# A change to a kernel

A Trainium2 kernel in raw Bass. Each change is traced through the code before it is run; then its result is given, and at the end why.

## The inputs

From the reference program:

~~~python
D_MODEL = 1024
BATCH = 1
SEQ = 512
DEPTH = 1
CHUNK = 64
MIX_WIDTH = D_MODEL
ATTN_WIDTH = MIX_WIDTH // 2
ATTN_HEAD_DIM = 64
ATTN_HEADS = ATTN_WIDTH // ATTN_HEAD_DIM
ATTN_KV_HEADS = max(1, ATTN_HEADS // 4)
ATTN_GROUP = ATTN_HEADS // ATTN_KV_HEADS
WINDOW = 128
WIN_CHUNKS = WINDOW // CHUNK
DN_WIDTH = MIX_WIDTH - ATTN_WIDTH
DN_HEAD_DIM = 128
DN_HEADS = DN_WIDTH // DN_HEAD_DIM
DN_CONV_WIDTH = 4
N_EXPERTS = 32
TOP_K = 4
D_FF = D_MODEL
SWIGLU_LIMIT = 7.0
SWIGLU_ALPHA = 1.702
MOE_BLOCK = 128
NORM_EPS = 1e-6
IN_SIZES = (ATTN_HEADS * ATTN_HEAD_DIM, ATTN_KV_HEADS * ATTN_HEAD_DIM, ATTN_KV_HEADS * ATTN_HEAD_DIM,
            DN_WIDTH, DN_WIDTH, DN_WIDTH, DN_WIDTH, DN_HEADS, DN_HEADS)
IN_WIDTH = sum(IN_SIZES)
IN_SPLITS = tuple(int(s) for s in np.cumsum(IN_SIZES)[:-1])
kernel_name = "hybrid_swa_sink_gdn_moe_block"
_drawn_inputs = setup_inputs
def setup_inputs(seed: int = 0) -> dict:
    key = jax.random.key(seed)
    ks = jax.random.split(key, 18)
    f32 = jnp.float32
    L = DEPTH
    nrm = lambda k, s: jax.random.normal(k, s, f32)
    x = nrm(ks[0], (BATCH, SEQ, D_MODEL))
    norm_mix_w = 1.0 + 0.02 * nrm(ks[1], (L, D_MODEL))
    w_in = nrm(ks[2], (L, D_MODEL, IN_WIDTH)) * D_MODEL ** -0.5
    attn_q_norm_w = 1.0 + 0.02 * nrm(ks[3], (L, ATTN_HEAD_DIM))
    attn_k_norm_w = 1.0 + 0.02 * nrm(ks[4], (L, ATTN_HEAD_DIM))
    attn_sinks = 0.5 * nrm(ks[5], (L, ATTN_HEADS))
    dn_conv_w = nrm(ks[6], (L, DN_CONV_WIDTH, 3 * DN_WIDTH)) * DN_CONV_WIDTH ** -0.5
    dn_a_log = jnp.log(jax.random.uniform(ks[7], (L, DN_HEADS), f32, 1.0, 16.0))
    dt = jnp.exp(jax.random.uniform(ks[8], (L, DN_HEADS), f32, math.log(1e-3), math.log(1e-1)))
    dn_dt_bias = dt + jnp.log(-jnp.expm1(-dt))
    dn_out_norm_w = 1.0 + 0.02 * nrm(ks[9], (L, DN_HEAD_DIM))
    w_out = nrm(ks[10], (L, MIX_WIDTH, D_MODEL)) * MIX_WIDTH ** -0.5
    norm_ffn_w = 1.0 + 0.02 * nrm(ks[11], (L, D_MODEL))
    router_w = nrm(ks[12], (L, D_MODEL, N_EXPERTS)) * D_MODEL ** -0.5
    router_b = 0.01 * nrm(ks[13], (L, N_EXPERTS))
    expert_w_gate_up = nrm(ks[14], (L, N_EXPERTS, D_MODEL, 2 * D_FF)) * D_MODEL ** -0.5
    expert_b_gate_up = 0.01 * nrm(ks[15], (L, N_EXPERTS, 2 * D_FF))
    expert_w_down = nrm(ks[16], (L, N_EXPERTS, D_FF, D_MODEL)) * D_FF ** -0.5
    expert_b_down = 0.01 * nrm(ks[17], (L, N_EXPERTS, D_MODEL))
    return {"x": x, "norm_mix_w": norm_mix_w, "w_in": w_in, "attn_q_norm_w": attn_q_norm_w,
            "attn_k_norm_w": attn_k_norm_w, "attn_sinks": attn_sinks, "dn_conv_w": dn_conv_w,
            "dn_a_log": dn_a_log, "dn_dt_bias": dn_dt_bias, "dn_out_norm_w": dn_out_norm_w,
            "w_out": w_out, "norm_ffn_w": norm_ffn_w, "router_w": router_w, "router_b": router_b,
            "expert_w_gate_up": expert_w_gate_up, "expert_b_gate_up": expert_b_gate_up,
            "expert_w_down": expert_w_down, "expert_b_down": expert_b_down}
def setup_inputs(seed=0):
    import zlib
    import numpy as np
    out = dict(_drawn_inputs(seed))
    spreads = {}
    factors = {'attn_q_norm_w': 5.147,
     'attn_k_norm_w': 6.252,
     'attn_sinks': 8.0,
     'expert_b_gate_up': 8.0,
     'expert_b_down': 8.0,
     'dn_out_norm_w': 2.697,
     'router_b': 3.101}
    for name, (base, spread) in spreads.items():
        noise = np.random.default_rng([zlib.crc32(name.encode()), seed]).standard_normal(out[name].shape)
        drawn = base * np.exp(spread * noise) if base else spread * noise
        out[name] = __import__('jax').numpy.asarray(drawn.astype(out[name].dtype))
    for name, factor in factors.items():
        out[name] = (out[name] * factor).astype(out[name].dtype)
    return out
~~~

## The kernel

This version passes the check below. Parts that the changes do not touch are left out, as marked.

~~~python
from contextlib import ExitStack
import numpy as np
import concourse.bass as bass
from concourse import mybir
from concourse.alu_op_type import AluOpType as ALU
ACT = mybir.ActivationFunctionType
AX = mybir.AxisListType
F32 = mybir.dt.float32
I32 = mybir.dt.int32
U32 = mybir.dt.uint32
P = 128
D = 1024
S = 512
NT = S // P
KD = D // P
# ... lines 16 to 20 left out
NE, TOPK = 32, 4
# ... lines 22 to 24 left out
MAXB = S * TOPK // BT + NE
QW = 256
# ... lines 27 to 33 left out
def hybrid_block(nc, x, norm_mix_w, w_in, qn_w, kn_w, sinks, conv_w, a_log, dt_bias, out_norm_w, w_out,
                 norm_ffn_w, router_w, router_b, w_gu, b_gu, w_dn, b_dn, out):
    ctx = ExitStack()
    with ctx:
# ... lines 38 to 40 left out
        def S_(name):
            if name not in sems:
                sems[name] = ctx.enter_context(nc.semaphore(name))
            return sems[name]
        h_d = nc.dram_tensor("h_scratch", (S, D), F32).ap()
        hn_d = nc.dram_tensor("hn_scratch", (S * 4, QW), F32).ap()
        y_d = nc.dram_tensor("y_scratch", (MAXB * BT, D), F32).ap()
        WE = [sb("W0", 24576), sb("W1", 24576)]
        W0, W1 = WE
        GUW = [w[:, 0:16384].rearrange("p (k n) -> p k n", k=KD) for w in WE]
        DNW = [w[:, 16384:24576].rearrange("p (k n) -> p k n", k=KD) for w in WE]
        ident = sb("ident", P)
# ... lines 53 to 58 left out
        BGU = [sb("BGU0", 2 * QW), sb("BGU1", 2 * QW)]
        BDN = [sb("BDN0", QW), sb("BDN1", QW)]
        IDX = sb("IDX", MAXB + 1, U32)
        IDXC = sb("IDXC", 2, U32)
        LASTB = sb("LASTB", NE, I32)
# ... lines 64 to 66 left out
        def small(at, n):
            return SM[:, at:at + n]
# ... lines 69 to 80 left out
        SSH, RSH = small(408, 4), small(412, 4)
# ... lines 82 to 86 left out
        UT = W0[:, 4096:8192].rearrange("p (k n) -> p k n", k=KD)
        SL = [W0[:, 8192 + i * 2080:8192 + i * 2080 + 2080].rearrange("p (k n) -> p k n", k=KD) for i in range(NSL)]
# ... lines 89 to 98 left out
        QTM, KTM, VTM = [W1[:, 2048 * i:2048 * i + 2048].rearrange("p (t h n) -> p t h n", t=NT, h=HD)
                         for i in range(3)]
        OB = W1[:, 0:2048].rearrange("p (t n) -> p t n", t=NT)
        WO0 = W1[:, 2048:6144].rearrange("p (k n) -> p k n", k=4)
        DZ = W1[:, 6144:8224].rearrange("p (t n) -> p t n", t=NT)
        CAT = W1[:, 20480:24576].rearrange("p (k n) -> p k n", k=KD)
        def slot(i, c):
            if c >= 2:
                at = 512 * (2 * i + c - 2)
                return W0[:, at:at + 512]
            n = 2 * i + c
            return W1[:, 8224 + 512 * n:8736 + 512 * n] if n < 23 else W0[:, 22272 + 512 * (n - 23):22784 + 512 * (n - 23)]
        names = ["KH", "KB", "QN", "QE", "KBEG", "KTE", "VB", "KHT", "KBT", "QET", "QNT", "DEC", "LT"]
        B = [{n: slot(i, c) for i, n in enumerate(names)} for c in range(NT)]
        for b in B:
            b.update(INT=b["KH"], CT=b["KB"], P1=b["QN"], USOL=b["QE"], U=b["KHT"], T=b["KBT"], WT=b["QNT"], VN=b["DEC"])
        STATES = [STATE, B[0]["T"]]
        QNB = [W1[:, 8224 + 640 * i:8864 + 640 * i] for i in range(2)]
        PB = [W1[:, 9504 + 512 * i:10016 + 512 * i] for i in range(2)]
        PT = W1[:, 10528:11040]
        SQA = W1[:, 11040:11680]
        NW = W1[:, 11680:12704]
        CWR = W1[0:48, 12704:12832]
# ... lines 122 to 130 stand in the diff
        LG = W0[:, 23584:23712].rearrange("p (t n) -> p t n", t=NT)
        MX8 = W0[:, 23712:23744].rearrange("p (t n) -> p t n", t=NT)
        MI8 = W0[:, 23744:23776].bitcast(U32).rearrange("p (t n) -> p t n", t=NT)
        MIF = W0[:, 23776:23808].rearrange("p (t n) -> p t n", t=NT)
        RT = W0[:, 20480:22272]
        OH = RT[:, 0:512].rearrange("p (t k e) -> p t k e", t=NT, k=TOPK)
        MASK = RT[:, 512:640].rearrange("p (t e) -> p t e", t=NT)
        IO32 = RT[:, 640:672]
        IOM = RT[:, 672:800]
        IOB = RT[:, 800:800 + MAXB + 1]
        ONE32 = RT[:, 900:932]
        STRU = RT[:, 932:1060]
        ONER = RT[:, 1060:1188]
        TOK4 = RT[:, 1188:1192]
# ... lines 145 to 152 left out
        LT_ = W1[:, 20480:24576]
        OHB = LT_[:, 0:512].rearrange("p (i e) -> p i e", e=NE)
# ... lines 155 to 159 left out
        PS = [ctx.enter_context(nc.psum_tensor(f"PS{i}", [P, 512], F32))[:, :] for i in range(4)]
# ... lines 161 to 165 left out
        RANKS = [PS[i][:, 0:NE] for i in (6, 7, 0, 1)]
        GPS, DPS, XPS, ATPS, RPS = PS[0], PS[1][:, 0:QW], PS[2][:, 0:QW], PS[3][:, 0:QW], PS[6][:, 0:P]
        def bc(v, n):
            a = v.shape[1]
            return v.rearrange("p (a o) -> p a o", o=1).to_broadcast([P, a, n])
        def bm(v, a):
            return v.rearrange("p (o n) -> p o n", o=1).to_broadcast([P, a, v.shape[1]])
        def h4(v):
            return v.rearrange("p (h n) -> p h n", h=HD)
        def even(v, lv):
            return v.rearrange("p (h b two s) -> p h b two s", h=HD, two=2, s=LEVELS[lv])[:, :, :, 0, :]
        def compact(v, lv):
            return v[:, 0:HD * P // 2].rearrange("p (h b s) -> p h b s", h=HD, s=LEVELS[lv])
        block = ctx.enter_context(nc.Block())
        def rep(v, n=P):
            return v.partition_broadcast(n)
        NORM_AT = {6: (0,), 7: (1,), 8: (2,), 9: (3, 4), 10: (5, 6, 7)}
# ... lines 183 to 188 stand in the diff
                for half in range(2):
                    sp.dma_start(SKT[64 * half:64 * half + 64, :],
                                sinks.rearrange("(g two) -> two g", two=2)[half].partition_broadcast(64),
                                allow_slow_non_contiguous=True).then_inc(S_("par_in"), 16)
                sp.dma_start(AL, rep(a_log)).then_inc(S_("par_in"), 16)
                sp.dma_start(DTB, rep(dt_bias)).then_inc(S_("par_in"), 16)
                sp.dma_start(ZNW, rep(out_norm_w)).then_inc(S_("par_in"), 16)
                sp.dma_start(CWR, conv_w.rearrange("j (t c) -> (j t) c", c=P)).then_inc(S_("par_in"), 16)
                rest = (MAXB - NE) * BT // P
                sp.wait_ge(S_("zeros"), 1)
                sp.dma_start(y_d[NE * BT:, :].rearrange("(p r) n -> p (r n)", p=P).rearrange("p (a n) -> p a n", n=2 * P),
                            AT[:, :].rearrange("p (o n) -> p o n", o=1).to_broadcast([P, rest * D // (2 * P), 2 * P])).then_inc(S_("y_out"), 16)
            for t in range(NT):
                sp.dma_start(X[:, t, :], x[t * P:(t + 1) * P, :]).then_inc(S_(f"x_in{t}"), 16)
# ... lines 203 to 210 left out
                             w_in.rearrange("(k p) n -> p k n", p=P)[:, :, c0:c0 + w]).then_inc(S_(f"slab_in{n % NSL}"), 16)
                if n == 3:
                    sp.wait_ge(S_("tok_evac"), 3 * NT)
                    for i in range(3):
                        sp.dma_start(AVS[0:64, i, :], AQ[64:P, i, 640:768]).then_inc(S_("avs_in"), 16)
                        sp.dma_start(AVS[64:P, i, :], AQ[0:64, i + 1, 640:768]).then_inc(S_("avs_in"), 16)
            sp.wait_ge(S_("att_out"), NCH)
            wo_v = w_out[512:1024, :].rearrange("(k p) n -> p k n", p=P)
            sp.dma_start(WO1, wo_v).then_inc(S_("wo_in"), 16)
            sp.wait_ge(S_("kq_scaled"), 3 * NT)
            sp.wait_ge(S_("vb_ready"), NT)
            for kv in range(KV):
                sp.dma_start(WO0[kv * 64:kv * 64 + 64, :, :],
# ... lines 224 to 274 stand in the diff
                dn_part(e, p, range(2), through)
                sp.wait_ge(S_("y_free"), e - 1)
                biases(e, p)
            with sp.Fori(1, NE // 2) as r:
                reload(2 * r, 0)
                reload(2 * r + 1, 1)
            through = sp.value_load(LASTB[0:1, NE - 2:NE - 1], min_val=0, max_val=MAXB - 1) + 1
            sp.wait_ge(S_("gu_ps"), through)
            for t in range(NT):
                sp.dma_start(HF[:, t, :], h_d[t * P:(t + 1) * P, :]).then_inc(S_("hf_in"), 16)
            for t in range(NT):
                sp.wait_ge(S_("summed"), t + 1)
                sp.dma_start(out[t * P:(t + 1) * P, :], HF[:, t, :]).then_inc(S_("out_done"), 16)
            sp.wait_ge(S_("out_done"), 16 * NT)
        @block.gpsimd
        def _(g):
            g.memset(AT[:, :], 0.0).then_inc(S_("zeros"), 1)
            g.memset(ident[:, :], 0.0).then_inc(S_("p_a"), 1)
            g.memset(ONES, 1.0).then_inc(S_("ones"), 1)
            for b in BGU + BDN:
# ... lines 295 to 298 left out
            g.affine_select(out=ident[:, :], in_=ident[:, :], compare_op=ALU.not_equal, fill=1.0, base=0,
                            pattern=[[-1, P]], channel_multiplier=1).then_inc(S_("ident"), 1)
# ... lines 301 to 318 left out
            for c in range(NT):
# ... lines 320 to 324 left out
                g.tensor_tensor(h4(b["KTE"]), h4(b["KH"]), bc(EGD[:, hs], P), ALU.mult).then_inc(S_("p_c"), 1)
                g.wait_ge(S_("kq_scaled"), 3 * c + 3)
                g.tensor_tensor(h4(b["QE"]), h4(b["QN"]), bc(EG[:, hs], P), ALU.mult).then_inc(S_("qe_ready"), 1)
                g.tensor_tensor(h4(b["KBEG"]), h4(b["KB"]), bc(EG[:, hs], P), ALU.mult).then_inc(S_("scaled_pool"), 1)
            for c in range(NT):
                g.tensor_tensor(h4(B[c]["VB"]), VTM[:, c, :, :], bc(BETA[:, 4 * c:4 * c + 4], P), ALU.mult).then_inc(S_("vb_ready"), 1)
            g.wait_ge(S_("dn_out"), NT)
            g.iota(PJI, pattern=[[0, 1]], base=0, channel_multiplier=1).then_inc(S_("consts"), 1)
            g.iota(TOK4, pattern=[[512, 4]], base=0, channel_multiplier=4, allow_small_or_imprecise_dtypes=True).then_inc(S_("consts"), 1)
            g.iota(IO32, pattern=[[1, 32]], base=0, channel_multiplier=0, allow_small_or_imprecise_dtypes=True).then_inc(S_("consts"), 1)
            g.iota(IOM.rearrange("p (a b) -> p a b", a=4), pattern=[[0, 4], [1, 32]], base=0, channel_multiplier=0, allow_small_or_imprecise_dtypes=True).then_inc(S_("consts"), 1)
            g.iota(IOB, pattern=[[1, MAXB + 1]], base=0, channel_multiplier=0, allow_small_or_imprecise_dtypes=True).then_inc(S_("consts"), 1)
            g.memset(ONE32, 1.0).then_inc(S_("consts"), 1)
            g.memset(ONER, 1.0).then_inc(S_("consts"), 1)
            g.memset(STRU, 1.0).then_inc(S_("consts"), 1)
            g.wait_ge(S_("consts"), 8)
            g.affine_select(out=STRU, in_=STRU, compare_op=ALU.is_gt, fill=0.0, base=0,
                            pattern=[[1, P]], channel_multiplier=-1).then_inc(S_("consts"), 1)
            g.wait_ge(S_("outproj"), 2 * NT)
            for t in range(NT):
                g.wait_ge(S_("tpos"), t + 1)
                for k in range(TOPK):
                    g.tensor_scalar(T1[:, t, k, :], IOM, TPOS[:, 4 * t + k:4 * t + k + 1], TOK4[:, t:t + 1], ALU.is_equal, ALU.mult).then_inc(S_("t1_ready"), 1)
            g.wait_ge(S_("lists_done"), 1)
            g.wait_ge(S_("hn_out"), 16 * NT)
            nb = g.value_load(LASTB[0:1, NE - 1:NE], min_val=NE - 1, max_val=MAXB - 1) + 1
            def gather(i):
                g.tensor_copy(IDXC[:, 0:1], IDX[:, bass.ds(i, 1)]).then_inc(S_("idx_cur"), 1)
                g.wait_ge(S_("lists_done"), 1)
                g.wait_ge(S_("idx_cur"), i + 1)
                g.indirect_dma_start(out=XG[:, :], out_offset=None, in_=hn_d,
                                     in_offset=bass.IndirectOffsetOnAxis(ap=IDXC[:, 0:1], axis=0)).then_inc(S_("gathered"), 16)
            gather(0)
            with g.Fori(1, nb + 1) as i:
                g.wait_ge(S_("xt_ps"), i)
                g.wait_ge(S_("gathered"), i * 16)
                gather(i)
            g.wait_ge(S_("y_out"), (nb + 1) * 16)
            for i in range(4 * TOPK):
                g.indirect_dma_start(out=YG[:, i, :], out_offset=None, in_=y_d,
                                     in_offset=bass.IndirectOffsetOnAxis(ap=SLOT[:, i:i + 1], axis=0)).then_inc(S_(f"yg_in{i // TOPK}"), 16)
        @block.scalar
        def _(a):
            def ut_copies(t):
                for half in range(2):
                    n = 2 * t + half
                    a.wait_ge(S_("ut_ps"), n + 1)
                    a.activation(UT[:, 4 * half:4 * half + 4, t * P:(t + 1) * P], h4(PS[2 + half]), ACT.Copy).then_inc(S_("ut_ready"), 1)
            def tok_unit(n):
# ... lines 374 to 377 left out
                a.activation(dst, PA[n % 2][:, 0:w], ACT.Copy).then_inc(S_("tok_evac"), 1)
            for t in range(NT):
# ... lines 380 to 382 left out
                a.activation(W1[:, 0:D], X[:, t, :], ACT.Square, accum_out=SSX[:, t:t + 1]).then_inc(S_("ssx"), 1)
# ... lines 384 to 407 left out
            def qk_copies(t):
                a.wait_ge(S_("qk_ps"), t + 1)
                a.activation(QNT[:, 2 * t:2 * t + 2, :, :].rearrange("p c h q -> p h c q"),
                             TA.rearrange("p (h c q) -> p h c q", h=4, c=2), ACT.Copy)
                a.activation(KNT[:, t * P:(t + 1) * P], TB[:, 0:P], ACT.Copy).then_inc(S_("kt_ready"), 1)
            qk_copies(0)
            qk_copies(1)
            def square(n):
# ... lines 416 to 419 left out
                a.activation(h4(SQD[n % 2]), [QTM, KTM][n // NT][:, n % NT, :, :], ACT.Square).then_inc(S_("sq_done"), 1)
            def prepare(c):
# ... lines 422 to 424 left out
                for i, n in enumerate(("KHT", "KBT", "QNT", "QET")):
                    a.wait_ge(S_("dt_ps"), 4 * c + i + 1)
                    a.activation(b[n], PS[4 + i % 2], ACT.Copy).then_inc(S_("dt_ready"), 1)
            for i in range(CHU + 2):
# ... lines 429 to 449 left out
                if 1 <= i <= NCH:
# ... lines 451 to 455 left out
                    a.activation(PT[0:k, :], TA[0:k, :], ACT.Copy).then_inc(S_("pt_ready"), 1)
                if 2 <= i:
# ... lines 458 to 461 left out
                    a.activation(dst, h4(XP), ACT.Copy).then_inc(S_("tm_evac"), 1)
                if 2 <= i < NCH + 2:
                    n = i - 2
                    a.wait_ge(S_("pv_ps"), n + 1)
                    a.activation(CAT[:, 0:4, n * CH:(n + 1) * CH], AO[:, 0:256].rearrange("p (h q) -> p h q", h=4), ACT.Copy).then_inc(S_("att_out"), 1)
# ... lines 467 to 472 left out
            def t0_copy(c):
                a.wait_ge(S_("t0_ps"), c + 1)
                a.activation(B[c]["T"], PS[c % 2], ACT.Copy).then_inc(S_("t_ready"), 1)
            t0_copy(0)
            t0_copy(1)
            for m in range(len(LEVELS) * NT + 2):
                if m < len(LEVELS) * NT:
                    a.wait_ge(S_("p1_ps"), m + 1)
                    a.activation(B[m % NT]["P1"][:, 0:HD * 64], PS[4 + m % 2][:, 0:HD * 64], ACT.Copy).then_inc(S_("p1_ready"), 1)
                if m < 2:
                    t0_copy(m + 2)
                if m >= 2:
                    a.wait_ge(S_("tt_ps"), m - 1)
                    a.activation(B[(m - 2) % NT]["U"], PS[7 - 6 * (m % 2)], ACT.Copy).then_inc(S_("u_upd"), 1)
            def uw_copies(c):
                a.wait_ge(S_("uw_ps"), 2 * c + 1)
                a.activation(B[c]["USOL"], PS[2], ACT.Copy).then_inc(S_("uw"), 1)
                a.wait_ge(S_("uw_ps"), 2 * c + 2)
                a.activation(B[c]["WT"], PS[3], ACT.Copy).then_inc(S_("uw"), 1)
            def dcat_copy(c):
                a.wait_ge(S_("dcat_ps"), c + 1)
                a.activation(CAT[:, 4:8, c * P:(c + 1) * P], h4(PS[2 + c % 2]), ACT.Copy).then_inc(S_("dcat"), 1)
            uw_copies(0)
            uw_copies(1)
            for i in range(NT + 1):
                if i < NT:
                    a.wait_ge(S_("o_ps"), i + 1)
                    a.activation(OB[:, i, :], PS[6 - 2 * (i % 2)], ACT.Copy).then_inc(S_("o_evac"), 1)
                    a.wait_ge(S_("o_evac"), i + 1)
                    if i + 2 < NT:
                        uw_copies(i + 2)
                    a.activation(B[i]["LT"], OB[:, i, :], ACT.Square).then_inc(S_("sq_done"), 1)
                else:
                    dcat_copy(0)
                if i:
                    cs = slice(4 * (i - 1), 4 * i)
                    a.wait_ge(S_("meansq"), NT + 2 + i)
                    a.activation(RSO[:, cs], SSO[:, cs], ACT.Sqrt).then_inc(S_("sqrt"), 1)
            for c in range(1, NT):
# ... lines 512 to 523 stand in the diff
            last = a.value_load(LASTB[0:1, NE - 1:NE], min_val=NE - 1, max_val=MAXB - 1)
            nb = last + 1
            def xt_copy(i):
                a.activation(XT[:, :], XPS, ACT.Copy).then_inc(S_("xt_ready"), 1)
            def sigmoid(i):
                a.wait_ge(S_("gate_ready"), i + 1)
                a.wait_ge(S_("act_ready"), i) if not isinstance(i, int) or i else None
                a.activation(SIG[:, :], GU[:, 0:QW], ACT.Sigmoid, scale=ALPHA).then_inc(S_("sig_ready"), 1)
            def at_copy(i):
                a.wait_ge(S_("at_ps"), i + 1)
                a.wait_ge(S_("d_ps"), i + 1)
                a.activation(AT[:, :], ATPS, ACT.Copy).then_inc(S_("at_ready"), 1)
            def y_store(i):
                a.wait_ge(S_("y_ready"), i + 2)
# ... lines 538 to 541 left out
            a.wait_ge(S_("gu_ps"), 1)
# ... lines 543 to 545 left out
            with a.Fori(1, nb) as i:
                at_copy(i - 1)
                a.wait_ge(S_("xt_ps"), i + 2)
                a.wait_ge(S_("gu_ps"), i + 1)
# ... lines 550 to 555 left out
        def _(pe):
            def mm(o, l, r, st, sp_):
                return pe.matmul(o, l, r, start=st, stop=sp_)
            pe.wait_ge(S_("ident"), 1)
            def u_transposes(t):
                pe.wait_ge(S_("u_ready"), t + 1)
                for half in range(2):
                    n = 2 * t + half
                    if n >= 2:
                        pe.wait_ge(S_("ut_ready"), n - 1)
                    for j in range(4):
                        k = 4 * half + j
                        last = pe.transpose(PS[2 + half][:, j * P:(j + 1) * P], X[:, t, k * P:(k + 1) * P], ident[:, :])
# ... lines 569 to 577 left out
            def tok_unit(n):
# ... lines 579 to 585 left out
                for k in range(KD):
                    last = mm(PA[n % 2][:, 0:w], UT[:, k, t * P:(t + 1) * P], SL[s % NSL][:, k, 0:w], k == 0, k == KD - 1)
                last.then_inc(S_("proj_ps"), 1)
                if t == NT - 1:
                    pe.transpose(TB[:, 0:P], ident[:, :], ident[:, :]).then_inc(S_("slab_used"), 1)
# ... lines 591 to 595 left out
            def conv_unit(i):
# ... lines 597 to 600 left out
                for k in range(KD):
                    last = mm(PA[n % 2], SL[s % NSL][:, k, (i % 2) * P:(i % 2) * P + P], UT[:, k, :], k == 0, k == KD - 1)
                last.then_inc(S_("proj_ps"), 1)
            pe.wait_ge(S_("par_in"), 16 * 8)
            pe.transpose(XP[:, 0:48], CWR, ident[0:48, 0:48]).then_inc(S_("cw_ps"), 1)
            conv_unit(0)
            def qk_transposes(t):
# ... lines 608 to 611 left out
                for h in range(4):
                    pe.transpose(TA[:, h * P:(h + 1) * P], q[:, h * P:(h + 1) * P], ident[:, :])
                pe.transpose(TB[:, 0:P], q[:, 512:640], ident[:, :]).then_inc(S_("qk_ps"), 1)
# ... lines 615 to 618 left out
            def headwise(bank, sem, l, r):
                for h in range(HD):
                    hs = slice(h * P, (h + 1) * P)
                    last = mm(bank[:, hs], l[:, hs], r[:, hs], True, True)
                last.then_inc(S_(sem), 1)
            def dt(c, i, n, ready, count):
# ... lines 625 to 628 left out
                for h in range(HD):
                    last = pe.transpose(PS[4 + m % 2][:, h * P:(h + 1) * P], B[c][n][:, h * P:(h + 1) * P], ident[:, :])
# ... lines 631 to 637 left out
            def prepare(c):
                if c:
                    pe.wait_ge(S_("dsub"), c)
                for h in range(HD):
                    last = mm(AO[:, h * P:(h + 1) * P], GV[:, 4 * c + h:4 * c + h + 1].to_broadcast([P, P]), TRIU, True, True)
# ... lines 643 to 649 left out
            for i in range(CHU + 2):
                if i < CHU:
                    if i:
                        conv_unit(i)
                    if i % 2:
                        pe.transpose(TB[:, 0:P], ident[:, :], ident[:, :]).then_inc(S_("slab_used"), 1)
                if 2 <= i < NCH + 2:
# ... lines 657 to 664 left out
                    for kv in range(KV):
                        last = mm(AO[64 * kv:64 * kv + 64, 0:256], v[:, 64 * kv:64 * kv + 64], PT[0:k, 256 * kv:256 * kv + 256], True, True)
# ... lines 667 to 671 left out
                if i < NCH:
                    if i == 1:
# ... lines 674 to 676 left out
                        mm(AO[:, 0:16], TRIU, GV, True, True)
                        mm(AO[:, 16:32], ONES, GV, True, True).then_inc(S_("g_ps"), 1)
# ... lines 679 to 681 left out
                    for kv in range(KV):
                        rows = slice(64 * kv, 64 * kv + 64)
                        for hp in range(2):
                            last = mm(PSC[:, kv, hp * P:hp * P + k1 - k0],
                                      QNT[rows, i, 2 * hp:2 * hp + 2, :].rearrange("p h q -> p (h q)"), KNT[rows, k0:k1], True, True)
                    last.then_inc(S_("sc_ps"), 1)
                if 1 <= i <= NCH:
# ... lines 689 to 695 left out
                    for g in range(4):
                        last = pe.transpose(TA[0:k, g * P:(g + 1) * P], PB[n % 2][:, g * P:g * P + k], ident[:, :])
                    last.then_inc(S_("pt_ps"), 1)
                if 2 <= i:
# ... lines 700 to 705 left out
                    for t in range(NT):
                        last = pe.transpose(XP[:, t * P:(t + 1) * P], ST[u % 2][:, t * P:(t + 1) * P], ident[:, :])
# ... lines 708 to 716 left out
            def t0(c):
# ... lines 718 to 720 left out
                for h in range(HD):
                    hs = slice(h * P, (h + 1) * P)
                    last = pe.transpose(PS[c % 2][:, hs], B[c]["U"][:, hs], ident[:, :])
# ... lines 724 to 729 left out
            for m in range(STEPS + 2):
                if m < STEPS:
# ... lines 732 to 737 left out
                    for h in range(HD):
                        last = mm(compact(PS[4 + m % 2], m // NT)[:, h], b["CT"][:, h * P:(h + 1) * P], even(b["T"], m // NT)[:, h], True, True)
                    last.then_inc(S_("p1_ps"), 1)
                if 1 <= m <= STEPS:
# ... lines 742 to 748 left out
                    for h in range(HD):
                        last = mm(PS[6 - 6 * (n % 2)][:, h * 64:h * 64 + 64], b["U"][:, h * P:(h + 1) * P], b["P1"][:, h * 64:h * 64 + 64], True, True)
# ... lines 751 to 753 left out
                if m >= 2:
# ... lines 755 to 760 left out
                    for h in range(HD):
                        hs = slice(h * P, (h + 1) * P)
                        last = pe.transpose(PS[7 - 6 * (n % 2)][:, hs], B[n % NT]["T"][:, hs], ident[:, :])
# ... lines 764 to 770 left out
            def dcat(c):
# ... lines 772 to 774 left out
                for h in range(HD):
                    last = pe.transpose(PS[2 + c % 2][:, h * P:(h + 1) * P], OB[:, c, h * P:(h + 1) * P], ident[:, :])
                last.then_inc(S_("dcat_ps"), 1)
            early = [(half, k) for half in range(2) for k in range(4)]
            def early_outproj(count):
                for _ in range(count):
                    half, k = early.pop(0)
                    mm(PS[half], CAT[:, k, 0:P], WO0[:, k, half * 512:half * 512 + 512], k == 0, False)
# ... lines 783 to 786 left out
            for c in range(NT):
# ... lines 788 to 798 left out
                for h in range(HD):
                    hs = slice(h * P, (h + 1) * P)
                    o = PS[6 - 2 * (c % 2)][:, hs]
                    if c:
                        mm(o, b["QET"][:, hs], state[:, hs], True, False)
                    last = mm(o, b["INT"][:, hs], b["VN"][:, hs], c == 0, True)
                last.then_inc(S_("o_ps"), 1)
                if c + 2 < NT:
                    uw(c + 2)
            early_outproj(len(early))
            pe.wait_ge(S_("uw"), 2 * NT)
            dcat(0)
            def hn_transposes(t):
                pe.wait_ge(S_("hn_ready"), t + 1)
                pe.wait_ge(S_("dcat"), NT)
                for half in range(2):
                    if t:
# ... lines 816 to 829 stand in the diff
                pe.wait_ge(S_("consts"), 9)
                o = RANKS[t]
                for u in range(t):
                    mm(o, ONER, MASK[:, u, :], u == 0, False)
                mm(o, STRU, MASK[:, t, :], t == 0, True).then_inc(S_("rank_ps"), 1)
            for n in range(2 * NT):
                t, half = n // 2, n % 2
                if half == 0:
                    pe.wait_ge(S_("dcat"), t + 1)
                if n >= 2:
                    pe.wait_ge(S_("h_add"), n - 1)
                for k in range(0 if t else 4, KD):
                    w = WO0[:, k, :] if k < 4 else WO1[:, k - 4, :]
                    last = mm(PS[n % 2], CAT[:, k, t * P:(t + 1) * P], w[:, half * 512:half * 512 + 512], k == 0, k == KD - 1)
# ... lines 844 to 846 left out
                if half and t:
                    hn_transposes(t - 1)
                if half == 0 and t > 1:
                    if t == 2:
                        pe.wait_ge(S_("res_in"), 16 * (NT + 3))
# ... lines 852 to 860 left out
            pe.wait_ge(S_("hnt_ready"), 2 * NT)
            for u in range(NT):
                last = mm(PS[2][:, 0:NE], ONER, MASK[:, u, :], u == 0, u == NT - 1)
            last.then_inc(S_("count_ps"), 1)
            for i in range(4 * TOPK):
# ... lines 866 to 868 left out
                last = mm(PS[4][:, 0:MAXB + 1], T1[:, t, k, :], B1[:, t % NB1, k, :], i == 0, i == 4 * TOPK - 1)
                last.then_inc(S_("list_ps"), 1)
            pe.wait_ge(S_("gathered"), 16)
            def x_transposes(i):
                for half in range(2):
                    last = pe.transpose(XPS[:, half * P:(half + 1) * P], XG[:, half * P:(half + 1) * P], ident[:, :])
                last.then_inc(S_("xt_ps"), 1)
            def gate_up(i, p, rnd, first_of_expert, first):
# ... lines 877 to 879 left out
                for k in range(KD):
                    if first_of_expert and k % 2 == 0:
                        pe.wait_ge(S_(f"gu_in{p}{k // 2}"), rnd)
                    if k == 5:
                        pe.wait_ge(S_("gathered"), (i + 2) * 16)
# ... lines 885 to 888 left out
                    for j in range(4):
                        rhs = GUW[p][:, k, :].rearrange("p (g n) -> p g n", g=2)[:, :, j * QW:(j + 1) * QW]
                        last = pe.matmul(GPS[32 * j:32 * j + 32, :].rearrange("p (g n) -> p g n", g=2),
                                         XT[:, (k % 2) * P + (k // 2) * 32:(k % 2) * P + (k // 2) * 32 + 32], rhs,
                                         start=(k == 0), stop=(k == KD - 1), tile_position=(0, 32 * j), skip_group_check=True)
                    if k % 2:
                        last.then_inc(S_(f"gu_read{k // 2}" if k < KD - 1 else "gu_ps"), 1)
            def act_transposes():
                for half in range(2):
                    last = pe.transpose(ATPS[:, half * P:(half + 1) * P], GU[:, half * P:(half + 1) * P], ident[:, :])
                last.then_inc(S_("at_ps"), 1)
            def down(i, p, rnd):
                pe.wait_ge(S_("at_ready"), i + 1)
                pe.wait_ge(S_("y_ready"), i + 1)
                if rnd is not None:
                    pe.wait_ge(S_(f"dn_in{p}0"), rnd)
                    pe.wait_ge(S_(f"dn_in{p}1"), rnd)
                for k in range(KD):
                    for j in range(4):
                        last = pe.matmul(DPS[32 * j:32 * j + 32, :],
                                         AT[:, (k % 2) * P + (k // 2) * 32:(k % 2) * P + (k // 2) * 32 + 32],
                                         DNW[p][:, k, j * QW:(j + 1) * QW],
                                         start=(k == 0), stop=(k == KD - 1), tile_position=(0, 32 * j), skip_group_check=True)
                    if k == KD // 2 - 1:
                        last.then_inc(S_("dn_read"), 1)
                last.then_inc(S_("d_ps"), 1)
# ... lines 915 to 925 left out
            pe.transpose(RPS, ident[:, :], ident[:, :]).then_inc(S_("d_ps"), 1)
# ... lines 927 to 936 left out
            with pe.Fori(0, NE // 2 - 1) as r:
# ... lines 938 to 940 left out
            last = pe.value_load(LASTB[0:1, NE - 2:NE - 1], min_val=0, max_val=MAXB - 1)
            last = expert(NE - 1, 1, last, NE * 8, NE * 8)
            pe.wait_ge(S_("act_ready"), last + 1)
            act_transposes()
            down(last, 1, NE * 8)
        @block.vector
        def _(v):
            stt, tt, ts = v.scalar_tensor_tensor, v.tensor_tensor, v.tensor_scalar
# ... lines 949 to 954 left out
            for t in range(NT):
                r = RSX[:, t:t + 1]
                v.wait_ge(S_("ssx"), t + 1)
                ts(SSX[:, t:t + 1], SSX[:, t:t + 1], 1.0 / D, EPS, ALU.mult, ALU.add).then_inc(S_("meansq"), 1)
                v.wait_ge(S_("sqrt"), t + 1)
                link(v.reciprocal(r, r))
                stt(out=X[:, t, :], in0=X[:, t, :], scalar=RSX[:, t:t + 1], in1=NW, op0=ALU.mult, op1=ALU.mult).then_inc(S_("u_ready"), 1)
            v.wait_ge(S_("par_in"), 16 * 8)
            link(stt(out=KWT, in0=KWT, scalar=DH ** -0.5, in1=SIG[:, 0:64], op0=ALU.mult, op1=ALU.mult))
# ... lines 964 to 987 left out
            for t in range(NT):
                tt(h4(DZ[:, t, 0:512]), h4(DZ[:, t, 0:512]), bm(ZNW, HD), ALU.mult).then_inc(S_("zw"), 1)
# ... lines 990 to 1006 left out
            def taps(i):
# ... lines 1008 to 1014 left out
                for j in range(1, 4):
                    v.wait_ge(S_("conv"), 4 * i + j)
                    col = (3 - j) * 12 + i
                    stt(out=cv[:, j:S], in0=src[:, 0:S - j], scalar=CW[:, col:col + 1], in1=cv[:, j:S],
# ... lines 1019 to 1048 left out
            def scaled(c):
                b = B[c]
                hs = slice(4 * c, 4 * c + 4)
                tt(h4(b["KH"]), KTM[:, c, :, :], bc(RSQ[:, 8 * c + 4:8 * c + 8], P), ALU.mult).then_inc(S_("kq_scaled"), 1)
                v.wait_ge(S_("kq_scaled"), 3 * c + 1)
                tt(h4(b["KB"]), h4(b["KH"]), bc(BETA[:, hs], P), ALU.mult).then_inc(S_("kq_scaled"), 1)
                tt(h4(b["QN"]), QTM[:, c, :, :], bc(RSQ[:, 8 * c:8 * c + 4], P), ALU.mult).then_inc(S_("kq_scaled"), 1)
                v.wait_ge(S_("grow_ps"), c + 1)
                link(tt(h4(b["DEC"]), h4(AO), bc(GC[:, hs], P), ALU.subtract))
                tt(h4(b["DEC"]), h4(b["DEC"]), bm(NEGM, HD), ALU.add).then_inc(S_("dsub"), 1)
            def decayed(c):
# ... lines 1060 to 1067 left out
                link(tt(h4(b["CT"]), h4(b["LT"]), bm(MSK[0], HD), ALU.mult))
                tt(h4(b["U"]), bm(ident[:, :], HD), h4(b["CT"]), ALU.subtract).then_inc(S_("u_init"), 1)
                v.wait_ge(S_("u_init"), c + 1)
                tt(h4(b["CT"]), h4(b["LT"]), bm(MSK[1], HD), ALU.mult).then_inc(S_("ct"), 1)
            for i in range(CHU + 1):
# ... lines 1073 to 1086 left out
                for n in NORM_AT.get(i, ()):
                    at = 8 * (n % NT) + 4 * (n // NT)
                    v.wait_ge(S_("sq_done"), n + 1)
                    v.tensor_reduce(SSQ[:, at:at + 4], h4(SQD[n % 2]), AX.X, ALU.add).then_inc(S_("ssq"), 1)
# ... lines 1091 to 1111 left out
            for m in range(len(LEVELS) * NT):
# ... lines 1113 to 1115 left out
                if lv < len(LEVELS) - 1:
                    tt(h4(b["CT"]), h4(b["LT"]), bm(MSK[lv + 2], HD), ALU.mult).then_inc(S_("ct"), 1)
            v.wait_ge(S_("dn_act"), 7)
            v.wait_ge(S_("zw"), NT)
            for i in range(NT + 2):
                if i < NT:
# ... lines 1122 to 1128 left out
                    if 0 < i < NT - 1:
                        v.wait_ge(S_("o_ps"), i)
                        v.wait_ge(S_("state"), i)
                        link(tt(h4(new), h4(old), bc(EGL[:, 4 * i:4 * i + 4], P), ALU.mult))
# ... lines 1133 to 1137 left out
                if 1 <= i <= NT:
                    c = i - 1
                    v.wait_ge(S_("sq_done"), 8 + c + 1)
                    v.tensor_reduce(SSO[:, 4 * c:4 * c + 4], h4(B[c]["LT"]), AX.X, ALU.add).then_inc(S_("ssq"), 1)
                    v.wait_ge(S_("ssq"), 8 + c + 1)
                    ts(SSO[:, 4 * c:4 * c + 4], SSO[:, 4 * c:4 * c + 4], 1.0 / P, EPS, ALU.mult, ALU.add).then_inc(S_("meansq"), 1)
                if i >= 2:
# ... lines 1145 to 1147 left out
                    link(tt(h4(OB[:, c, :]), h4(OB[:, c, :]), bc(RSO[:, 4 * c:4 * c + 4], P), ALU.mult))
                    tt(OB[:, c, :], OB[:, c, :], DZ[:, c, 0:512], ALU.mult).then_inc(S_("dn_out"), 1)
            v.wait_ge(S_("res_in"), 16 * (NT + 3))
            def top4(t):
                v.wait_ge(S_("lg_ps"), t + 1)
                tt(LG[:, t, :], PS[5][:, 0:NE], RB, ALU.add).then_inc(S_("logits"), 1)
# ... lines 1154 to 1157 left out
                ts(GATE[:, 4 * t:4 * t + 4], MX8[:, t, 0:4], MX8[:, t, 0:1], None, ALU.subtract).then_inc(S_("v_gate"), 1)
                v.wait_ge(S_("consts"), 9)
                link(tt(OH[:, t], bm(IO32, TOPK), bc(MIF[:, t, 0:TOPK], NE), ALU.is_equal))
                v.tensor_reduce(MASK[:, t, :], OH[:, t].rearrange("p k e -> p e k"), AX.X, ALU.add).then_inc(S_("mask"), 1)
            def positions(t):
                r = slice(4 * t, 4 * t + 4)
                v.wait_ge(S_("rank_ps"), t + 1)
                v.wait_ge(S_("mask"), t + 1)
                link(tt(OHR, OH[:, t], bm(RANKS[t], TOPK), ALU.mult))
                link(v.tensor_reduce(RK[:, r], OHR, AX.X, ALU.add))
                link(v.tensor_copy(RKI[:, r], RK[:, r]))
                link(ts(RKI[:, r], RKI[:, r], 5, None, ALU.logical_shift_right))
                link(v.tensor_copy(RKB[:, r], RKI[:, r]))
                stt(out=TPOS[:, r], in0=RKB[:, r], scalar=-float(BT), in1=RK[:, r], op0=ALU.mult, op1=ALU.add).then_inc(S_("tpos"), 1)
# ... lines 1172 to 1185 stand in the diff
            positions(0)
            positions(1)
            v.wait_ge(S_("consts"), 9)
            link(ts(PJI, PJI, 5, None, ALU.logical_shift_right))
            link(v.tensor_copy(PJ, PJI))
            top4(3)
            positions(2)
            v.wait_ge(S_("count_ps"), 1)
            link(ts(NBI, PS[2][:, 0:NE], float(BT - 1), None, ALU.add))
            link(ts(NBI, NBI, 5, None, ALU.logical_shift_right))
            link(ts(NBF, NBI, 1.0, None, ALU.max))
            link(v.tensor_tensor_scan(BEF, ONE32, NBF, 0.0, ALU.mult, ALU.add))
            link(tt(BSF, BEF, NBF, ALU.subtract))
            positions(3)
# ... lines 1200 to 1208 left out
            link(stt(out=SLOT[:, :], in0=BSK, scalar=float(BT), in1=RK, op0=ALU.mult, op1=ALU.add))
# ... lines 1210 to 1216 left out
            def activate(i, p, first):
                v.wait_ge(S_("gu_ps"), i + 1)
                if not first:
                    v.wait_ge(S_("at_ps"), i)
                tt(GU[:, :], GPS, BGU[p][:, :], ALU.add).then_inc(S_("gu_evac"), 1)
# ... lines 1222 to 1227 left out
                stt(out=GU[:, 0:QW], in0=GU[:, QW:2 * QW], scalar=1.0, in1=SIG[:, :], op0=ALU.add, op1=ALU.mult).then_inc(S_("act_ready"), 1)
            def spread_biases(e, p, rnd):
                v.wait_ge(S_(f"bias_in{p}"), rnd)
                v.sem_inc(S_("bias_passed"), 1)
                v.stream_shuffle(BGU[p][:, :], BGU[p][:, :], [0] * 32).then_inc(S_("bias_spread"), 1)
                v.stream_shuffle(BDN[p][:, :], BDN[p][:, :], [0] * 32).then_inc(S_("bias_spread"), 1)
                v.wait_ge(S_("bias_spread"), 2 * (e + 1))
            def y_evac(i, p):
                v.wait_ge(S_("d_ps"), i + 2)
                v.wait_ge(S_("y_out"), (i + 1) * 16)
                tt(Y[:, :], DPS, BDN[p][:, :], ALU.add).then_inc(S_("y_ready"), 1)
# ... lines 1239 to 1260 left out
            with v.Fori(0, NE // 2 - 1) as r:
# ... lines 1262 to 1264 left out
            last = v.value_load(LASTB[0:1, NE - 2:NE - 1], min_val=0, max_val=MAXB - 1)
            last = expert(NE - 1, 1, last, NE * 16)
            y_evac(last, 1)
            v.wait_ge(S_("hf_in"), 16 * NT)
            for t in range(NT):
                v.wait_ge(S_(f"yg_in{t}"), 16 * TOPK)
                for k in range(TOPK):
                    i = TOPK * t + k
                    ins = stt(out=HF[:, t, :], in0=YG[:, i, :], scalar=GATE[:, i:i + 1], in1=HF[:, t, :], op0=ALU.mult, op1=ALU.add)
# ... lines 1274 to 1280 left out
def kernel(**inputs):
# ... lines 1282 to 1291 left out
    out = nc.dram_tensor("out_0", (S, D), _mybir.dt.float32, kind="ExternalOutput").ap()
    hybrid_block(nc, *args, out)
    r = _run(nc, [arrays], core_ids=[0])
    return r.results[0]["out_0"].reshape(1, S, D)
~~~

## The check

Each version is built for the chip and then run in the instruction-level simulator with its race detector on. The run must end, and the outputs must be finite and agree with the reference within bounds. A version can fail by a data race, a semaphore race, a deadlock, NaN or inf, wrong values, a read of memory that it has not written, or a refusal by the build. The simulator fills memory that was never written with NaN and refuses most reads of bytes that still belong to an earlier tile.

## Change 1, to the kernel above

~~~diff
--- before.py
+++ after.py
@@ -122,9 +122,9 @@
         CW = W0[:, 23808:23856]
         ZNW = W0[:, 23856:23984]
         SQD = SGZ
-        HN = W1[:, 6144:10240].rearrange("p (t n) -> p t n", t=NT)
-        H = W1[:, 10240:14336].rearrange("p (t n) -> p t n", t=NT)
-        HNT = W1[:, 16384:20480].rearrange("p (k n) -> p k n", k=KD)
+        HNT = [W1[:, D * i:D * i + D].rearrange("p (k n) -> p k n", k=KD) for i in range(2)]
+        HN = [W1[:, 6144 + D * i:6144 + D * i + D] for i in range(2)]
+        H = [W1[:, at:at + D] for at in (9216, 10240, 11264, 8192)]
         FW = W0[:, 22272:23296]
         RW = W0[:, 23296:23552].rearrange("p (k n) -> p k n", k=KD)
         RB = W0[:, 23552:23584]
@@ -183,6 +183,22 @@
         EARLY = 11
         @block.sync
         def _(sp):
+            def biases(e, p):
+                sp.dma_start(BGU[p][0:P:32, :].rearrange("p (g n) -> p g n", g=2),
+                             b_gu[e].rearrange("(g j n) -> j g n", g=2, j=4)).then_inc(S_(f"bias_in{p}"), 16)
+                sp.dma_start(BDN[p][0:P:32, :], b_dn[e].rearrange("(j n) -> j n", j=4)).then_inc(S_(f"bias_in{p}"), 16)
+            def gu_part(e, p, parts, through=None):
+                for q in parts:
+                    if through is not None:
+                        sp.wait_ge(S_(f"gu_read{q}" if q < 3 else "gu_ps"), through)
+                    sp.dma_start(GUW[p][:, 2 * q:2 * q + 2, :],
+                                 w_gu[e].rearrange("(k p) n -> p k n", p=P)[:, 2 * q:2 * q + 2, :]).then_inc(S_(f"gu_in{p}{q}"), 16)
+            def dn_part(e, p, parts, through=None):
+                for q in parts:
+                    if through is not None:
+                        sp.wait_ge(S_("dn_read"), through) if q == 0 else sp.wait_ge(S_("d_ps"), through + 1)
+                    sp.dma_start(DNW[p][:, 4 * q:4 * q + 4, :],
+                                 w_dn[e].rearrange("(k p) n -> p k n", p=P)[:, 4 * q:4 * q + 4, :]).then_inc(S_(f"dn_in{p}{q}"), 16)
             def small_parameters():
                 sp.dma_start(KWT, rep(kn_w)).then_inc(S_("par_in"), 16)
                 sp.dma_start(SIG[:, 0:64], rep(qn_w)).then_inc(S_("par_in"), 16)
@@ -224,51 +240,41 @@
                              w_out[kv * 256:kv * 256 + 256, :].rearrange("(h d) n -> d h n", h=HP)).then_inc(S_("wo_in"), 16)
             sp.wait_ge(S_("kv_ps"), 2)
             sp.wait_ge(S_("o_ps"), 2)
-            for t in range(NT):
-                sp.dma_start(H[:, t, :], x[t * P:(t + 1) * P, :]).then_inc(S_("res_in"), 16)
+            for t in range(NT - 1):
+                sp.dma_start(H[t], x[t * P:(t + 1) * P, :]).then_inc(S_("res_in"), 16)
             sp.wait_ge(S_("dn_out"), 2)
             sp.dma_start(FW, rep(norm_ffn_w)).then_inc(S_("res_in"), 16)
             sp.dma_start(RW, router_w.rearrange("(k p) n -> p k n", p=P)).then_inc(S_("res_in"), 16)
             sp.dma_start(RB, rep(router_b)).then_inc(S_("res_in"), 16)
             sp.wait_ge(S_("dn_out"), NT)
+            sp.dma_start(H[NT - 1], x[(NT - 1) * P:, :]).then_inc(S_("res_in"), 16)
             for q in range(4):
                 sp.dma_start(GUW[0][:, 2 * q:2 * q + 2, :],
                              w_gu[0].rearrange("(k p) n -> p k n", p=P)[:, 2 * q:2 * q + 2, :]).then_inc(S_(f"gu_in0{q}"), 16)
             for t in range(NT):
                 sp.wait_ge(S_("h_add"), 2 * t + 2)
-                sp.dma_start(h_d[t * P:(t + 1) * P, :], H[:, t, :]).then_inc(S_("h_out"), 16)
+                sp.dma_start(h_d[t * P:(t + 1) * P, :], H[t]).then_inc(S_("h_out"), 16)
                 sp.wait_ge(S_("hn_ready"), t + 1)
-                sp.dma_start(hn_d[t * 512:(t + 1) * 512, :].rearrange("(p j) n -> p (j n)", j=4), HN[:, t, :]).then_inc(S_("hn_out"), 16)
-            def biases(e, p):
-                sp.dma_start(BGU[p][0:P:32, :].rearrange("p (g n) -> p g n", g=2),
-                             b_gu[e].rearrange("(g j n) -> j g n", g=2, j=4)).then_inc(S_(f"bias_in{p}"), 16)
-                sp.dma_start(BDN[p][0:P:32, :], b_dn[e].rearrange("(j n) -> j n", j=4)).then_inc(S_(f"bias_in{p}"), 16)
-            def gu_part(e, p, parts, through=None):
-                for q in parts:
-                    if through is not None:
-                        sp.wait_ge(S_(f"gu_read{q}" if q < 3 else "gu_ps"), through)
-                    sp.dma_start(GUW[p][:, 2 * q:2 * q + 2, :],
-                                 w_gu[e].rearrange("(k p) n -> p k n", p=P)[:, 2 * q:2 * q + 2, :]).then_inc(S_(f"gu_in{p}{q}"), 16)
-            def dn_part(e, p, parts, through=None):
-                for q in parts:
-                    if through is not None:
-                        sp.wait_ge(S_("dn_read"), through) if q == 0 else sp.wait_ge(S_("d_ps"), through + 1)
-                    sp.dma_start(DNW[p][:, 4 * q:4 * q + 4, :],
-                                 w_dn[e].rearrange("(k p) n -> p k n", p=P)[:, 4 * q:4 * q + 4, :]).then_inc(S_(f"dn_in{p}{q}"), 16)
+                sp.dma_start(hn_d[t * 512:(t + 1) * 512, :].rearrange("(p j) n -> p (j n)", j=4), HN[t % 2]).then_inc(S_("hn_out"), 16)
+                if t == 0:
+                    gu_part(1, 1, [3])
+                    dn_part(1, 1, [0])
             sp.wait_ge(S_("bias_zeros"), 4)
             biases(0, 0)
             sp.wait_ge(S_("outproj"), 2 * NT)
             dn_part(0, 0, [0])
+            sp.wait_ge(S_("h_out"), 16 * NT)
+            gu_part(1, 1, [2])
+            sp.wait_ge(S_("hn_out"), 16 * NT)
+            sp.wait_ge(S_("hnt_ps"), 2 * NT)
+            gu_part(1, 1, [1])
+            sp.wait_ge(S_("lg_ps"), NT)
             gu_part(1, 1, [0])
-            sp.wait_ge(S_("hn_out"), 16 * NT)
-            sp.wait_ge(S_("h_out"), 16 * NT)
-            sp.wait_ge(S_("hnt_ps"), 2 * NT)
-            gu_part(1, 1, [1, 2, 3])
             sp.wait_ge(S_("lists_done"), 1)
             sp.wait_ge(S_("gathered"), 16)
             dn_part(0, 0, [1])
             biases(1, 1)
-            dn_part(1, 1, [0, 1])
+            dn_part(1, 1, [1])
             def reload(e, p):
                 through = sp.value_load(LASTB[0:1, bass.ds(e - 2, 1)], min_val=0, max_val=MAXB - 1) + 1
                 gu_part(e, p, range(4), through)
@@ -512,12 +518,17 @@
                 dcat_copy(c)
             for t in range(NT):
                 a.wait_ge(S_("h_add"), 2 * t + 2)
-                a.activation(HN[:, t, :], H[:, t, :], ACT.Square, accum_out=SSH[:, t:t + 1]).then_inc(S_("ssh"), 1)
+                if t >= 2:
+                    a.wait_ge(S_("hn_out"), 16 * (t - 1))
+                    a.wait_ge(S_("hnt_ps"), 2 * (t - 1))
+                a.activation(HN[t % 2], H[t], ACT.Square, accum_out=SSH[:, t:t + 1]).then_inc(S_("ssh"), 1)
                 a.wait_ge(S_("meansq"), 2 * NT + 3 + t)
                 a.activation(RSH[:, t:t + 1], SSH[:, t:t + 1], ACT.Sqrt).then_inc(S_("sqrt"), 1)
                 for half in range(2):
                     a.wait_ge(S_("hnt_ps"), 2 * t + half + 1)
-                    a.activation(HNT[:, 4 * half:4 * half + 4, t * P:(t + 1) * P], h4(PS[2 + half]), ACT.Copy).then_inc(S_("hnt_ready"), 1)
+                    if t >= 2:
+                        a.wait_ge(S_("lg_ps"), t - 1)
+                    a.activation(HNT[t % 2][:, 4 * half:4 * half + 4, :], h4(PS[2 + half]), ACT.Copy).then_inc(S_("hnt_ready"), 1)
             a.wait_ge(S_("v_gate"), NT)
             a.activation(GATE[:, :], GATE[:, :], ACT.Exp).then_inc(S_("gexp"), 1)
             a.wait_ge(S_("lists_done"), 1)
@@ -816,14 +827,14 @@
                         pe.wait_ge(S_("hnt_ready"), 2 * t - 1 + half)
                     for j in range(4):
                         k = 4 * half + j
-                        last = pe.transpose(PS[2 + half][:, j * P:(j + 1) * P], HN[:, t, k * P:(k + 1) * P], ident[:, :])
+                        last = pe.transpose(PS[2 + half][:, j * P:(j + 1) * P], HN[t % 2][:, k * P:(k + 1) * P], ident[:, :])
                     last.then_inc(S_("hnt_ps"), 1)
             def logits(t):
                 pe.wait_ge(S_("hnt_ready"), 2 * t + 2)
                 if t:
                     pe.wait_ge(S_("logits"), t)
                 for k in range(KD):
-                    last = mm(PS[5][:, 0:NE], HNT[:, k, t * P:(t + 1) * P], RW[:, k, :], k == 0, k == KD - 1)
+                    last = mm(PS[5][:, 0:NE], HNT[t % 2][:, k, :], RW[:, k, :], k == 0, k == KD - 1)
                 last.then_inc(S_("lg_ps"), 1)
             def ranks(t):
                 pe.wait_ge(S_("mask"), t + 1)
@@ -1172,14 +1183,14 @@
             for t in range(NT):
                 for half in range(2):
                     v.wait_ge(S_("outproj"), 2 * t + half + 1)
-                    hh = H[:, t, half * 512:half * 512 + 512]
+                    hh = H[t][:, half * 512:half * 512 + 512]
                     tt(hh, hh, PS[half], ALU.add).then_inc(S_("h_add"), 1)
                 v.wait_ge(S_("h_add"), 2 * t + 2)
                 v.wait_ge(S_("ssh"), t + 1)
                 ts(SSH[:, t:t + 1], SSH[:, t:t + 1], 1.0 / D, EPS, ALU.mult, ALU.add).then_inc(S_("meansq"), 1)
                 v.wait_ge(S_("sqrt"), 2 * NT + 3 + t)
                 link(v.reciprocal(RSH[:, t:t + 1], RSH[:, t:t + 1]))
-                stt(out=HN[:, t, :], in0=H[:, t, :], scalar=RSH[:, t:t + 1], in1=FW, op0=ALU.mult, op1=ALU.mult).then_inc(S_("hn_ready"), 1)
+                stt(out=HN[t % 2], in0=H[t], scalar=RSH[:, t:t + 1], in1=FW, op0=ALU.mult, op1=ALU.mult).then_inc(S_("hn_ready"), 1)
                 if t >= 2:
                     top4(t - 2)
             top4(2)
~~~

### Trace

1. The hunks, in diff order.
- Views: HNT becomes two 1024-column buffers at W1[0:2048]. HN becomes two at W1[6144:8192]. H[0], H[1], H[2] sit at 9216, 10240 and 11264, and H[3] at 8192.
- SP: `biases`, `gu_part` and `dn_part` move up as definitions.
- SP: H[3] loads after `dn_out >= NT`. HN stores read `HN[t % 2]`. Expert 1's parts are loaded in the order gu 3, dn 0 (at t == 0), gu 2, gu 1, gu 0, dn 1.
- ACT: at t >= 2 there are new waits on `hn_out` at 16*(t-1), `hnt_ps` at 2*(t-1), and `lg_ps` at t-1.
- PE and DVE: indices only.

2. Column map of expert 1's weights in W1.
- gu part q is 4096q to 4096q+4096. dn 0 is 16384:20480 and dn 1 is 20480:24576.
- gu 0 therefore covers HNT and half of WO0 (2048:6144). gu 1 covers the rest of WO0 and HN. gu 2 (8192:12288) covers exactly the four H tiles. gu 3 and dn 0 cover only old slots.

3. H loads 0 to 2 go to 9216:12288. Slot n is at 8224+512n, so these are n=1 (tail of KH c1, now INT), n=2 and 3 (KB, now CT), n=4 and 5 (P1), and n=6 and 7 (USOL). Is INT of chunk 1 still read? Its last reader is `mm(o, b["INT"][:, hs], b["VN"][:, hs], c == 0, True)` at c=1, which signals `o_ps` 2, and SP runs `sp.wait_ge(S_("o_ps"), 2)` first. CT and P1 belong to the inversion, and USOL feeds VN; all precede that matmul. No overlap remains live.

4. H[3] at 8192:9216 lies over the DZ tail (to 8224) and KH c0/c1. DZ's last reader is the multiply that increments `dn_out`, and the load stands after `sp.wait_ge(S_("dn_out"), NT)`. `res_in` still totals 3+3+1 = 7 = NT+3 transfers, and the printed waits ask for all of them.

5. gu 3 (12288:16384) and dn 0 (16384:20480) are issued after `hn_ready` 1. Are delta-net operands there still in use? These are KBEG, KTE, VB, U, T (also STATES[1]), QET, WT and VN of chunks 0 and 1. `hn_ready` 1 comes from DVE after all four `dn_out` increments, which need every `o_ps`. The old HNT no longer lives there. Views on lines 145 to 159 are left out; LT_, the printed base of the list work, starts at 20480, in dn 1, which still follows `lists_done`. Nothing printed conflicts.

6. HNT over OB (0:2048). ACT writes HNT after `hnt_ps`, and `hn_transposes` has `pe.wait_ge(S_("dcat"), NT)`, so the OB transposes are finished. Reuse at t=2 waits for `lg_ps` 1 and at t=3 for `lg_ps` 2, matching logits(0) and logits(1), the last readers of each buffer.

7. Can those waits lock up? On PE, hn_transposes(t-1) runs at n=2t+1. The half == 0, t > 1 branch evidently holds logits(t-2), although its body is left out. Logits(0) at n=4 needs `hnt_ready` 2, from ACT trip 0. Logits(1) at n=6 needs `logits` 1, from top4(0) after DVE trip 2. DVE trip 2 needs ACT's square of t=2, which needs `hnt_ps` 2 (PE n=3) and store 0, already issued by SP. No cycle appears.

8. The late SP parts. gu 2 waits for `h_out` 64; the loop has already passed `hn_ready` 4, so the DVE and ACT reads of H[3] are done as well. gu 1 waits for `outproj` 8, `hn_out` 64 and `hnt_ps` 8. gu 0 waits for `lg_ps` 4. Each part has its own semaphore `gu_in1q` or `dn_in1q`, with one increment of 16 in this round. These hold.

9. HN reuse. At t=2 ACT overwrites HN[0], which SP's store 0 reads. The guard is `a.wait_ge(S_("hn_out"), 16 * (t - 1))`, that is 16. Which increments can bring `hn_out` to 16? Store t carries `.then_inc(S_("hn_out"), 16)` for every t, all on one semaphore.
- SP issues store 0 after `hn_ready` 1. It then issues gu 3 and dn 0, passes `h_add` 4, stores H[1], passes `hn_ready` 2 and issues store 1. No SP line in that stretch waits for `hn_out`.
- `hn_ready` 2 is incremented by DVE in trip 1, which depends on ACT's square and sqrt of t=1. None of those depends on store 0 having completed.
- So stores 0 and 1 can both be in flight while ACT stands at the wait for 16.

10. Could queue order make the first 16 belong to store 0? Both stores leave from SP. The Trainium skill's DMA page says completion is not FIFO per issuing engine: up to 16 engines each add one independently. It adds that two in-flight DMAs sharing a semaphore can satisfy a threshold before the earlier one has fully landed, and asks for one semaphore per in-flight slot. Eight engines from each store make 16 with half of store 0 unfinished. The `hnt_ps` wait covers only PE's reads of HN[0].

11. At t=3 the wait is for 32, protecting store 1's HN[1]. Store 2 follows `hn_ready` 3, which DVE reaches without store 1 being complete, so stores 1 and 2 mix in the same way.

12. Is such a partial wait already present in the passing code? The earlier `hn_out` waits were all for 16*NT, the full total. Other partially awaited streams are split (`x_in{t}`, `slab_in{n % NSL}`, `gu_in{p}{q}`, `yg_in{...}`) or serialised: `gathered` by waiting for i*16 before the next gather, `y_out` by DVE's wait for (i + 1) * 16 before the `y_ready` increment that the next store waits for. The new wait is the first printed one on an intermediate count with two transfers open.

13. Weighing. Space, bounds, operand kinds and the liveness of the overlays hold on the printed lines, and no deadlock shows. The fault is the intermediate `hn_out` wait, which increments of different stores can meet. The consequent overwrite of HN[0] under store 0 is the same fault seen as data, and met later. Values in a simulated run may well be right because store 0 starts much earlier. The forecast is a semaphore race on `hn_out`; the remaining chance of a pass rests on the detector taking same-queue stores as ordered.

Verdict before the run: it fails with a semaphore race (chance of passing: 21 in 100).

### Result

The version failed with a semaphore race.

~~~text
SemaphoreRace: Activation (I-1012) waits for semaphore $129 hn_out >= 16, which can be met by SP (I-117) (incremented it to 16) and also by SP (I-123) (incremented it to 32): on hardware the wait may pass after either.
~~~

## Trying a fix

Step 9 found this fault. Activation's `hn_out >= 16` is the wait at t=2; SP's I-117 and I-123, reaching 16 and 32, fit stores 0 and 1. Step 11's wait for 32 has the same slip. One semaphore per HN buffer cures both; the full-total waits must follow the split.

~~~diff
--- before.py
+++ after.py
@@ -256,5 +256,5 @@
                 sp.dma_start(h_d[t * P:(t + 1) * P, :], H[t]).then_inc(S_("h_out"), 16)
                 sp.wait_ge(S_("hn_ready"), t + 1)
-                sp.dma_start(hn_d[t * 512:(t + 1) * 512, :].rearrange("(p j) n -> p (j n)", j=4), HN[t % 2]).then_inc(S_("hn_out"), 16)
+                sp.dma_start(hn_d[t * 512:(t + 1) * 512, :].rearrange("(p j) n -> p (j n)", j=4), HN[t % 2]).then_inc(S_(f"hn_out{t % 2}"), 16)
                 if t == 0:
                     gu_part(1, 1, [3])
@@ -266,5 +266,6 @@
             sp.wait_ge(S_("h_out"), 16 * NT)
             gu_part(1, 1, [2])
-            sp.wait_ge(S_("hn_out"), 16 * NT)
+            for i in range(2):
+                sp.wait_ge(S_(f"hn_out{i}"), 16 * (NT // 2))
             sp.wait_ge(S_("hnt_ps"), 2 * NT)
             gu_part(1, 1, [1])
@@ -353,5 +354,6 @@
                     g.tensor_scalar(T1[:, t, k, :], IOM, TPOS[:, 4 * t + k:4 * t + k + 1], TOK4[:, t:t + 1], ALU.is_equal, ALU.mult).then_inc(S_("t1_ready"), 1)
             g.wait_ge(S_("lists_done"), 1)
-            g.wait_ge(S_("hn_out"), 16 * NT)
+            for i in range(2):
+                g.wait_ge(S_(f"hn_out{i}"), 16 * (NT // 2))
             nb = g.value_load(LASTB[0:1, NE - 1:NE], min_val=NE - 1, max_val=MAXB - 1) + 1
             def gather(i):
@@ -520,5 +522,5 @@
                 a.wait_ge(S_("h_add"), 2 * t + 2)
                 if t >= 2:
-                    a.wait_ge(S_("hn_out"), 16 * (t - 1))
+                    a.wait_ge(S_(f"hn_out{t % 2}"), 16)
                     a.wait_ge(S_("hnt_ps"), 2 * (t - 1))
                 a.activation(HN[t % 2], H[t], ACT.Square, accum_out=SSH[:, t:t + 1]).then_inc(S_("ssh"), 1)
~~~

Each ACT wait for 16 can now be met only by the earlier store of its own buffer: store 2 or 3 needs `hn_ready` 3 or 4, which needs ACT's square behind that wait. Two stores per semaphore total 32, as SP and Pool now ask. One more semaphore is used. The risks are a left-out wait on the old name, which would hang, and an overlay race in left-out views that the first error hid; neither looks likely. Chance of passing: 84 in 100.

The patched version passed the check.

The pass confirms the cause, and shows that no left-out wait on the old `hn_out` hangs the run; the patched version was not run on a chip. The patch cures the fault and gives up nothing of the change: stores 0 and 1 may still be open together, at the price of one more semaphore. The run did not test the t = 3 wait alone. The forecast guessed at left-out lines and said so.

## Why change 1 failed

A wait for a count protects a buffer only if no other DMA's increments can stand in for those that it means. An increment is safe when it is ordered after the wait, or after the increments that the wait counted; store 1's was ordered after neither. The message reports that either store could meet the wait, and the Trainium skill's DMA page warns that on hardware a wait can pass early when two DMAs in flight share one semaphore. Before the change each tile had its own part of HN, so no store's source was reused early, and the printed waits asked for the total.

On a chip, the wrong values would be in `hn_d`: 16 may be reached with store 0 unfinished, and it could then take overwritten bytes of `HN[0]`.

The trace in hindsight. Step 9 decided it, by asking which increments bring `hn_out` to 16, and step 10 supplied the rule; the message confirms both. One false detail stands in step 5: "WT and VN of chunks 0 and 1". VN is DEC, entry 11, so chunk 0 has n = 22 at W1 19488:20000, but chunk 1 has n = 23, which `slot` places in W0 at 22272; this changes nothing.

Step 5's list also omits the last 32 columns of USOL of chunk 1 (12288:12320), and step 2's "only old slots" is loose: CWR and the tail of NW lie there too, and 20000:20480 is no slot; the verdict does not rest on either. Step 7's order for logits, and step 5's remark on lists, rest on left-out lines; the pass of the patched version speaks for both.

The result settles step 13's doubt whether same-queue stores count as ordered: for this wait, the detector does not take the increments of these two stores so. Step 11's second instance was not named by the message; the patched version removes it too.

To carry over. When a full buffer becomes a ring and a wait for the total becomes a wait for part of it, check whether the next DMA on the same semaphore can be issued both before that wait passes and before the increments that it counts have arrived; one semaphore per buffer closes it only if the next store on that semaphore is ordered after the wait or after those increments.
